# A change to a kernel

A Trainium2 kernel in Tile. Each change is traced through the code before it is run; then its result is given, and at the end why.

## The reference

~~~python
import jax, jax.numpy as jnp
from jax import lax
import numpy as np
D_MODEL = 1024
BATCH = 1
SEQ = 1024
DEPTH = 1
EXPAND = 2
D_MIX = EXPAND * D_MODEL
HEAD_DIM = 64
D_SSD = D_MIX // 2
D_SB = D_MIX - D_SSD
N_SSD_HEADS = D_SSD // HEAD_DIM
N_SB_HEADS = D_SB // HEAD_DIM
SSD_GROUPS = 2
SSD_STATE = 128
CONV_WIDTH = 4
D_CONV = D_SSD + 2 * SSD_GROUPS * SSD_STATE
SSD_CHUNK = 128
SB_BLOCK = 128
D_FF = -(-8 * D_MODEL // (3 * 256)) * 256
N_MOD = 6
EPS = 1e-6
IN_SPLITS = [int(s) for s in np.cumsum([D_SSD, D_CONV, N_SSD_HEADS, D_SB, D_SB])]
D_IN_PROJ = IN_SPLITS[-1] + D_SB
kernel_name = "hymba_ssd_stickbreaking_adaln_block"
def rms_norm(x, w):
    xf = x.astype(jnp.float32)
    y = xf * lax.rsqrt(jnp.mean(xf * xf, axis=-1, keepdims=True) + EPS)
    return (y * w.astype(jnp.float32)).astype(x.dtype)
def causal_depthwise_conv(u, w, b):
    out = lax.conv_general_dilated(
        u, w[:, None, :], window_strides=(1,), padding=[(CONV_WIDTH - 1, 0)],
        dimension_numbers=("NWC", "WIO", "NWC"), feature_group_count=u.shape[-1])
    return out + b
def ssd_chunked(x, dt, a, b_mat, c_mat):
    bsz, seq, n_heads, p = x.shape
    g, n = b_mat.shape[2], b_mat.shape[3]
    e = n_heads // g
    nc, t = seq // SSD_CHUNK, SSD_CHUNK
    xg = (x * dt[..., None]).reshape(bsz, nc, t, g, e, p)
    a_dt = jnp.moveaxis((a * dt).reshape(bsz, nc, t, g, e), 2, -1)
    a_cs = jnp.cumsum(a_dt, axis=-1)
    bm = b_mat.reshape(bsz, nc, t, g, n)
    cm = c_mat.reshape(bsz, nc, t, g, n)
    idx = jnp.arange(t)
    causal = idx[:, None] >= idx[None, :]
    seg = a_cs[..., :, None] - a_cs[..., None, :]
    decay = jnp.exp(jnp.where(causal, seg, -jnp.inf))
    scores = jnp.einsum("bclgn,bcsgn->bcgls", cm, bm)
    y_diag = jnp.einsum("bcgls,bcgels,bcsgep->bclgep", scores, decay, xg)
    decay_states = jnp.exp(a_cs[..., -1:] - a_cs)
    states = jnp.einsum("bclgn,bcgel,bclgep->bcgepn", bm, decay_states, xg)
    chunk_decay = jnp.exp(a_cs[..., -1])
    def step(carry, inp):
        st, dec = inp
        return carry * dec[..., None, None] + st, carry
    init = jnp.zeros_like(states[:, 0])
    _, prev_states = lax.scan(step, init, (jnp.moveaxis(states, 1, 0), jnp.moveaxis(chunk_decay, 1, 0)))
    prev_states = jnp.moveaxis(prev_states, 0, 1)
    y_off = jnp.einsum("bclgn,bcgepn,bcgel->bclgep", cm, prev_states, jnp.exp(a_cs))
    return (y_diag + y_off).reshape(bsz, seq, n_heads, p)
def ssd_mixer(z, xbc, dt_raw, conv_w, conv_b, dt_bias, a_log, d_skip, norm_w):
    bsz, seq, _ = z.shape
    f32 = jnp.float32
    xbc = jax.nn.silu(causal_depthwise_conv(xbc, conv_w, conv_b)).astype(f32)
    xs = xbc[..., :D_SSD]
    bm = xbc[..., D_SSD:D_SSD + SSD_GROUPS * SSD_STATE].reshape(bsz, seq, SSD_GROUPS, SSD_STATE)
    cm = xbc[..., D_SSD + SSD_GROUPS * SSD_STATE:].reshape(bsz, seq, SSD_GROUPS, SSD_STATE)
    xh = xs.reshape(bsz, seq, N_SSD_HEADS, HEAD_DIM)
    dt = jax.nn.softplus(dt_raw.astype(f32) + dt_bias.astype(f32))
    a = -jnp.exp(a_log.astype(f32))
    y = ssd_chunked(xh, dt, a, bm, cm) + d_skip.astype(f32)[:, None] * xh
    y = y.reshape(bsz, seq, D_SSD) * jax.nn.silu(z.astype(f32))
    yg = y.reshape(bsz, seq, SSD_GROUPS, D_SSD // SSD_GROUPS)
    yg = yg * lax.rsqrt(jnp.mean(yg * yg, axis=-1, keepdims=True) + EPS)
    return (yg.reshape(bsz, seq, D_SSD) * norm_w.astype(f32)).astype(z.dtype)
def stick_breaking_mixer(q, k, v, q_norm_w, k_norm_w):
    bsz, seq, _ = q.shape
    f32 = jnp.float32
    q = rms_norm(q.reshape(bsz, seq, N_SB_HEADS, HEAD_DIM), q_norm_w).astype(f32).transpose(0, 2, 1, 3)
    k = rms_norm(k.reshape(bsz, seq, N_SB_HEADS, HEAD_DIM), k_norm_w).astype(f32).transpose(0, 2, 1, 3)
    vh = v.reshape(bsz, seq, N_SB_HEADS, HEAD_DIM).astype(f32).transpose(0, 2, 1, 3)
    scale = HEAD_DIM ** -0.5
    outs = []
    for blk in range(seq // SB_BLOCK):
        start, end = blk * SB_BLOCK, (blk + 1) * SB_BLOCK
        qb, kp, vp = q[:, :, start:end], k[:, :, :end], vh[:, :, :end]
        logits = jnp.einsum("bhqd,bhkd->bhqk", qb, kp) * scale
        t_pos = start + jnp.arange(SB_BLOCK)
        s_pos = jnp.arange(end)
        strict = s_pos[None, :] < t_pos[:, None]
        log_rem = jnp.where(strict, jax.nn.log_sigmoid(-logits), 0.0)
        log_between = lax.cumsum(log_rem, axis=3, reverse=True) - log_rem
        weights = jnp.where(strict, jnp.exp(jax.nn.log_sigmoid(logits) + log_between), 0.0)
        outs.append(jnp.einsum("bhqk,bhkd->bhqd", weights, vp))
    o = jnp.concatenate(outs, axis=2)
    return o.transpose(0, 2, 1, 3).reshape(bsz, seq, D_SB).astype(v.dtype)
def setup_inputs(seed: int = 0) -> dict:
    key = jax.random.key(seed)
    ks = jax.random.split(key, 24)
    f32 = jnp.float32
    nrm = lambda k, shape, s: jax.random.normal(k, shape, f32) * s
    dt0 = jnp.exp(jax.random.uniform(ks[8], (DEPTH, N_SSD_HEADS), f32,
                                     float(np.log(1e-3)), float(np.log(1e-1))))
    dt_bias = dt0 + jnp.log(-jnp.expm1(-dt0))
    return {
        "x": nrm(ks[0], (BATCH, SEQ, D_MODEL), 1.0),
        "c": nrm(ks[1], (BATCH, D_MODEL), 1.0),
        "w_ada": nrm(ks[2], (DEPTH, D_MODEL, N_MOD * D_MODEL), 0.5 * D_MODEL ** -0.5),
        "b_ada": nrm(ks[3], (DEPTH, N_MOD * D_MODEL), 0.01),
        "norm1_w": 1.0 + nrm(ks[4], (DEPTH, D_MODEL), 0.02),
        "w_in": nrm(ks[5], (DEPTH, D_MODEL, D_IN_PROJ), D_MODEL ** -0.5),
        "conv_w": nrm(ks[6], (DEPTH, CONV_WIDTH, D_CONV), CONV_WIDTH ** -0.5),
        "conv_b": nrm(ks[7], (DEPTH, D_CONV), 0.01),
        "dt_bias": dt_bias,
        "a_log": jnp.log(jax.random.uniform(ks[9], (DEPTH, N_SSD_HEADS), f32, 1.0, 16.0)),
        "d_skip": 1.0 + nrm(ks[10], (DEPTH, N_SSD_HEADS), 0.02),
        "ssd_norm_w": 1.0 + nrm(ks[11], (DEPTH, D_SSD), 0.02),
        "q_norm_w": 1.0 + nrm(ks[12], (DEPTH, HEAD_DIM), 0.02),
        "k_norm_w": 1.0 + nrm(ks[13], (DEPTH, HEAD_DIM), 0.02),
        "w_out": nrm(ks[14], (DEPTH, D_MIX, D_MODEL), D_MIX ** -0.5),
        "norm2_w": 1.0 + nrm(ks[15], (DEPTH, D_MODEL), 0.02),
        "w_gate": nrm(ks[16], (DEPTH, D_MODEL, D_FF), D_MODEL ** -0.5),
        "w_up": nrm(ks[17], (DEPTH, D_MODEL, D_FF), D_MODEL ** -0.5),
        "w_down": nrm(ks[18], (DEPTH, D_FF, D_MODEL), D_FF ** -0.5),
    }
def reference(x, c, w_ada, b_ada, norm1_w, w_in, conv_w, conv_b, dt_bias, a_log, d_skip,
              ssd_norm_w, q_norm_w, k_norm_w, w_out, norm2_w, w_gate, w_up, w_down):
    cond = jax.nn.silu(c)
    for layer in range(DEPTH):
        mod = (cond @ w_ada[layer] + b_ada[layer])[:, None, :]
        sh1, sc1, g1, sh2, sc2, g2 = jnp.split(mod, N_MOD, axis=-1)
        h = rms_norm(x, norm1_w[layer]) * (1.0 + sc1) + sh1
        proj = h @ w_in[layer]
        z, xbc, dt_raw, q, k, v = jnp.split(proj, IN_SPLITS, axis=-1)
        y_ssd = ssd_mixer(z, xbc, dt_raw, conv_w[layer], conv_b[layer], dt_bias[layer],
                          a_log[layer], d_skip[layer], ssd_norm_w[layer])
        y_sb = stick_breaking_mixer(q, k, v, q_norm_w[layer], k_norm_w[layer])
        mix = jnp.concatenate([y_ssd, y_sb], axis=-1) @ w_out[layer]
        x = x + g1 * mix
        h = rms_norm(x, norm2_w[layer]) * (1.0 + sc2) + sh2
        ffn = (jax.nn.silu(h @ w_gate[layer]) * (h @ w_up[layer])) @ w_down[layer]
        x = x + g2 * ffn
    return x
_drawn_inputs = setup_inputs
def setup_inputs(seed=0):
    import zlib
    import numpy as np
    out = dict(_drawn_inputs(seed))
    spreads = {}
    factors = {'b_ada': 4.602,
     'norm1_w': 8.0,
     'conv_b': 47.218,
     'd_skip': 64.0,
     'ssd_norm_w': 24.376,
     'q_norm_w': 8.0,
     'k_norm_w': 8.0,
     'norm2_w': 8.0}
    for name, (base, spread) in spreads.items():
        noise = np.random.default_rng([zlib.crc32(name.encode()), seed]).standard_normal(out[name].shape)
        drawn = base * np.exp(spread * noise) if base else spread * noise
        out[name] = __import__('jax').numpy.asarray(drawn.astype(out[name].dtype))
    for name, factor in factors.items():
        out[name] = (out[name] * factor).astype(out[name].dtype)
    return out
~~~

## The kernel

This version passes the check below. Parts that the changes do not touch are left out, as marked.

~~~python
from contextlib import ExitStack
import concourse.bass as bass
import concourse.tile as tile
from concourse import mybir
from concourse.masks import make_identity
F32 = mybir.dt.float32
F32R = mybir.dt.float32r
I32 = mybir.dt.int32
AF = mybir.ActivationFunctionType
ALU = mybir.AluOpType
PSUM = bass.MemoryType.PSUM
DRAM = bass.MemoryType.DRAM
P = 128
S = 1024
D = 1024
KT = D // P
TB = S // P
H = 16
HD = 64
NG = 2
DFF = 2816
NFF = DFF // P
EPS = 1e-6
RSQRT_MAGIC = 1597463007.0
def build(tc, t, dbg=None, stop=None):
# ... lines 26 to 28 left out
    st = ExitStack()
    chain = {"on": False, "last": None, "dve": None}
    def after(inst, earlier):
        tc.add_manual_dep(inst.ins, earlier.ins.name,
                          mybir.DependencyInfo(mybir.DependencyClass.NoSync, mybir.DependencyReason.DATA),
                          reason="issue order")
    def link(inst):
        if chain["on"]:
            if chain["last"] is not None:
                after(inst, chain["last"])
            chain["last"] = inst
    def mm(out, lhsT, rhs, start, stop):
        link(nc.tensor.matmul(out, lhsT, rhs, start=start, stop=stop))
    def tr(out, in_):
        link(nc.tensor.transpose(out=out, in_=in_, identity=ident))
    def mm3(out, sh, sl, mh, ml, start, stop):
        mm(out, sh, mh, start, False)
        mm(out, sh, ml, False, False)
        mm(out, sl, mh, False, stop)
    def f32(ap):
        return ap.bitcast(F32)
    def lo_of(lo, src, hi):
        return nc.vector.tensor_tensor(out=lo, in0=src, in1=f32(hi), op=ALU.subtract)
    x_d = t["x"][0]
    w_ada = t["w_ada"][0]
# ... lines 54 to 56 left out
    def kview(w, c0, n):
        return w[:, c0:c0 + n].rearrange("(k p) c -> p k c", p=P)
    const = st.enter_context(tc.tile_pool(name="const", bufs=1))
    dram = st.enter_context(tc.tile_pool(name="dram", bufs=1, space=DRAM))
    xbc_s = dram.tile([NG, 6, P, S], F32, name="xbc_s")
    csT_s = dram.tile([P, P], F32, name="csT_s")
    yssd_s = dram.tile([TB, P, KT, P], F32, name="yssd_s")
    ysb_s = dram.tile([TB, 2, 2, HD, KT, P], F32, name="ysb_s")
    ident = const.tile([P, P], F32, name="ident")
    make_identity(nc, ident)
    ones = const.tile([P, P], F32, name="ones")
    nc.gpsimd.memset(ones, 1.0)
    tri = const.tile([P, P], F32, name="tri")
    nc.gpsimd.affine_select(out=tri, in_=ones, compare_op=ALU.is_ge, fill=0.0, base=0,
                            pattern=[[1, P]], channel_multiplier=-1)
    sfx = const.tile([P, P], F32, name="sfx")
    nc.gpsimd.affine_select(out=sfx, in_=ones, compare_op=ALU.is_ge, fill=0.0, base=-1,
                            pattern=[[-1, P]], channel_multiplier=1)
    cols0 = const.tile([P, 80], F32, name="cols0")
    cols1 = const.tile([P, 62], F32, name="cols1")
# ... lines 77 to 80 left out
    cond = const.tile([P, KT], F32, name="cond")
    modT = const.tile([P, 16], F32, name="modT")
    sc2 = const.tile([P, KT], F32, name="sc2")
    yssq = const.tile([P, NG * TB], F32, name="yssq")
    sh2 = modT[:, 0:8]
    tiny = st.enter_context(tc.tile_pool(name="tiny", bufs=2))
    def rsqrt(n, src, scale, tag, eng=None):
        e = eng or nc.vector
        v = tiny.tile([P, n], F32, tag=tag + "v", name="rs_v")
        y = tiny.tile([P, n], F32, tag=tag + "y", name="rs_y")
        u = tiny.tile([P, n], F32, tag=tag + "u", name="rs_u")
        e.tensor_scalar(out=v, in0=src, scalar1=scale, scalar2=EPS, op0=ALU.mult, op1=ALU.add)
        e.tensor_scalar(out=y.bitcast(I32), in0=v.bitcast(I32), scalar1=-0.5, scalar2=RSQRT_MAGIC,
                        op0=ALU.mult, op1=ALU.add)
        for _ in range(3):
            e.tensor_tensor(out=u, in0=y, in1=y, op=ALU.mult)
            if eng is None:
                e.scalar_tensor_tensor(out=u, in0=u, scalar=-0.5, in1=v, op0=ALU.mult, op1=ALU.mult)
                e.scalar_tensor_tensor(out=y, in0=u, scalar=1.5, in1=y, op0=ALU.add, op1=ALU.mult)
# ... lines 100 to 104 left out
    def ada_acc(pool, j, acctag, accbufs, rawtag, rawbufs, rawpool=None):
        c0 = 2 * D + 512 * j
        acc = pool.tile([P, 512], F32, tag=acctag, bufs=accbufs, name="acc")
        for k in range(KT):
            raw = (rawpool or pool).tile([P, 512], F32, tag=rawtag, bufs=rawbufs, name="adaraw")
            dma(out=raw, in_=w_ada[k * P:(k + 1) * P, c0:c0 + 512])
            if k == 0:
                nc.vector.tensor_scalar(out=acc, in0=raw, scalar1=cond[:, 0:1], scalar2=None, op0=ALU.mult)
            else:
                nc.vector.scalar_tensor_tensor(out=acc, in0=raw, scalar=cond[:, k:k + 1], in1=acc,
                                               op0=ALU.mult, op1=ALU.add)
        return acc
    def ada_rows(acc, gate, j, ps):
        mm(ps, ones, acc, True, True)
        g = gate[:, j * 512:(j + 1) * 512]
        nc.vector.tensor_tensor(out=g, in0=g, in1=ps, op=ALU.add)
    apool = st.enter_context(tc.tile_pool(name="apool", bufs=16))
    def page(name):
        return apool.tile([P, S], F32R, tag="page", name=name)
# ... lines 124 to 127 left out
    psz = ssd.enter_context(tc.tile_pool(name="psz", bufs=2, space=PSUM))
    pss = ssd.enter_context(tc.tile_pool(name="pss", bufs=2, space=PSUM))
    xwp = xw.enter_context(tc.tile_pool(name="xwp", bufs=3, side="right"))
    psx = xw.enter_context(tc.tile_pool(name="psx", bufs=2, space=PSUM, side="right"))
    xw_tiles = {}
    pcount = [0]
    def ps(name, tag=None):
        pcount[0] += 1
        return pss.tile([P, 512], F32, tag=tag or "ab"[pcount[0] & 1], name=name)
    def load_x_weights(g, b, compute=True):
        fb = [4 * g, 4 * g + 1, 4 * g + 2, 4 * g + 3, 8 + g, 10 + g][b]
        c0 = D + fb * P
        raw = xwp.tile([P, KT, P], F32, tag="xraw", bufs=2, name="xraw")
        hi = xwp.tile([P, KT, P], F32R, tag="xhi", name="xhi")
        lo = xwp.tile([P, KT, P], F32R, tag="xlo", name="xlo")
        dma(out=raw, in_=kview(w_in, c0, P))
        xw_tiles[g, b] = (hi, lo, fb)
        def split():
            for k2 in range(0, KT, 4):
                s = slice(k2, k2 + 4)
                nc.scalar.copy(hi[:, s], raw[:, s])
                lo_of(lo[:, s], raw[:, s], hi[:, s])
        if not compute:
            return split
        split()
    with tc.tile_pool(name="start", bufs=1) as sp:
        rows0 = sp.tile([80, P], F32, name="rows0")
# ... lines 155 to 159 left out
        xt = [sp.tile([P, D], F32, name=f"xt{i}") for i in range(TB)]
        for i in range(TB):
            dma(out=xt[i], in_=x_d[i * P:(i + 1) * P, :])
        rows1 = sp.tile([62, P], F32, name="rows1")
# ... lines 164 to 169 left out
        for j in range(4):
            rs = []
            for k4 in range(0, KT, 4):
                r = sp.tile([P, 4, 2, 256], F32, tag="ada_raw", bufs=5, name="ada_raw")
# ... lines 174 to 177 left out
            if j == 0:
                splits = [load_x_weights(0, 4, False), load_x_weights(0, 5, False)]
        for rows, n, cols in ((rows0, 80, cols0), (rows1, 62, cols1)):
            pt = ps("pt0")
            nc.tensor.transpose(out=pt[:, :n], in_=rows, identity=ident[:n, :n])
            nc.vector.tensor_copy(cols, pt[:, :n])
        nc.vector.tensor_scalar(out=qnw, in0=qnw, scalar1=HD ** -0.5, scalar2=None, op0=ALU.mult)
        nc.scalar.activation(cond, cols0[:, 0:8], AF.Silu)
        ssq = sp.tile([P, TB], F32, name="ssq")
        for i in range(0, TB, 4):
            for ii in range(i, i + 4):
                junk = sp.tile([P, D], F32, tag="junk", name="junk")
# ... lines 190 to 196 left out
        for j in range(4):
            pc = ps("pc")[:, 0:4]
            acc = sp.tile([P, 512], F32, tag="acc", bufs=2, name="acc")
            nc.vector.tensor_scalar(out=acc, in0=ada_raw[j][0][:, 0], scalar1=cond[:, 0:1], scalar2=None, op0=ALU.mult)
            for k in range(1, KT):
                nc.vector.scalar_tensor_tensor(out=acc, in0=ada_raw[j][k // 4][:, k % 4], scalar=cond[:, k:k + 1], in1=acc,
# ... lines 203 to 205 left out
            shc = sp.tile([P, 2], F32, tag="shc", bufs=4, name="shc")
            scc = sp.tile([P, 2], F32, tag="scc", bufs=4, name="scc")
# ... lines 208 to 211 left out
            for kk in range(2):
                k = 2 * j + kk
                for half in range(2):
# ... lines 215 to 219 left out
                    hf = sp.tile([P, 512], F32, tag="hf", bufs=3, name="hf")
                    nc.scalar.activation(hf, pt, AF.Identity, scale=scc[:, kk:kk + 1], bias=shc[:, kk:kk + 1])
                    nc.scalar.copy(hh[k][:, s], hf)
                    lo_of(hl[k][:, s], hf, hh[k][:, s])
# ... lines 224 to 229 left out
    def x_matmuls(g, bs):
        res = {}
        for b in bs:
            for half in range(2):
                if len(bs) > 1 and b == bs[1]:
                    res[b, half] = psz.tile([P, 512], F32, tag="pz", name="pz")
                else:
                    res[b, half] = psx.tile([P, 512], F32, tag="px", name="px")
        def one(b, half, k):
            hi, lo, _ = xw_tiles[g, b]
            s = slice(half * 512, half * 512 + 512)
            mm3(res[b, half], hi[:, k], lo[:, k], hh[k][:, s], hl[k][:, s], k == 0, k == KT - 1)
# ... lines 242 to 251 left out
    def x_block(g, bs):
        res = x_matmuls(g, bs)
        for b in bs:
            fb = xw_tiles[g, b][2]
            u = xwp.tile([P, S + 3], F32, tag="xu", bufs=2, name="xu")
# ... lines 257 to 259 left out
            v = xwp.tile([P, S], F32, tag="xv", bufs=2, name="xv")
            nc.gpsimd.tensor_scalar(out=v, in0=u[:, 0:S], scalar1=convw[:, fb:fb + 1],
                                    scalar2=convb[:, fb:fb + 1], op0=ALU.mult, op1=ALU.add)
            for j in range(1, 4):
                nc.vector.scalar_tensor_tensor(out=v, in0=u[:, j:j + S], scalar=convw[:, 12 * j + fb:12 * j + fb + 1],
                                               in1=v, op0=ALU.mult, op1=ALU.add)
            nc.scalar.activation(v, v, AF.Silu)
            dma(out=xbc_s[g, b], in_=v)
    x_block(0, (4, 5))
    zp = ssd.enter_context(tc.tile_pool(name="zp", bufs=1))
    dtp = ssd.enter_context(tc.tile_pool(name="dtp", bufs=1))
    dtx = ExitStack()
    dtt = dtx.enter_context(tc.tile_pool(name="dtt", bufs=1))
    CH = TB * H
    dtw = dtt.tile([P, KT, H], F32, name="dtw")
    dma(out=dtw, in_=kview(w_in, 2560, H))
    dtw2 = dtt.tile([P, KT, 2 * H], F32R, name="dtw2")
    nc.scalar.copy(dtw2[:, :, 0:H], dtw)
    lo_of(dtw2[:, :, H:], dtw, dtw2[:, :, 0:H])
    dtu = dtt.tile([2 * H, S], F32, name="dtu")
    for half in range(2):
        s = slice(half * 512, half * 512 + 512)
        pu = ps("pu")
        for k in range(KT):
            mm(pu[0:2 * H, :], dtw2[:, k], hh[k][:, s], k == 0, False)
            mm(pu[0:2 * H, :], dtw2[:, k], hl[k][:, s], False, k == KT - 1)
        nc.scalar.copy(dtu[:, s], pu[0:2 * H, :])
    sel = dtt.tile([2 * H, H], F32, name="sel")
    nc.vector.tensor_tensor(out=sel, in0=ident[0:2 * H, 0:H], in1=ident[0:2 * H, H:2 * H], op=ALU.add)
    pd = ps("pd")
    for c in range(TB):
        mm(pd[:, c * H:(c + 1) * H], dtu[:, c * P:(c + 1) * P], sel, True, True)
    bc16 = dtp.tile([P, 3, H], F32, name="bc16")
    for i, n in enumerate(("dt_bias", "a_log", "d_skip")):
        dma(out=bc16[:, i], in_=t[n].broadcast_to([P, H]))
    dskip = bc16[:, 2]
    def pos_exp(out, x, n, tag):
        a = dtt.tile([P, n], F32, tag="pe_a", name="pe_a")
        nc.scalar.activation(out, x, AF.Sigmoid)
        nc.scalar.activation(a, x, AF.Sigmoid, scale=-1.0)
        nc.vector.reciprocal(a, a)
        nc.vector.tensor_tensor(out=out, in0=out, in1=a, op=ALU.mult)
    av = dtt.tile([P, H], F32, name="av")
    pos_exp(av, bc16[:, 1], H, "a")
    dtv = dtp.tile([P, CH], F32, name="dtv")
    dd = dtt.tile([P, CH], F32, name="dd")
    d3 = lambda ap: ap.rearrange("p (c h) -> p c h", h=H)
    bcc = lambda ap: ap.unsqueeze(1).to_broadcast([P, TB, H])
    nc.vector.tensor_tensor(out=d3(dd), in0=d3(pd[:, 0:CH]), in1=bcc(bc16[:, 0]), op=ALU.add)
    ab = dtt.tile([P, CH], F32, name="ab")
    nc.vector.scalar_tensor_tensor(out=ab, in0=dd, scalar=-1.0, in1=dd, op0=ALU.mult, op1=ALU.min)
    ee = dtt.tile([P, CH], F32, name="ee")
    pos_exp(ee, ab, CH, "e")
    ts_ = dtt.tile([P, CH], F32, name="ts_")
    nc.vector.tensor_scalar(out=ts_, in0=ee, scalar1=2.0, scalar2=None, op0=ALU.add)
    nc.vector.reciprocal(ts_, ts_)
    nc.vector.tensor_tensor(out=ee, in0=ee, in1=ts_, op=ALU.mult)
    s2 = dtt.tile([P, CH], F32, name="s2")
    nc.vector.tensor_tensor(out=s2, in0=ee, in1=ee, op=ALU.mult)
    nc.vector.tensor_scalar(out=ts_, in0=s2, scalar1=2.0 / 17, scalar2=2.0 / 15, op0=ALU.mult, op1=ALU.add)
    for m in (13, 11, 9, 7, 5, 3, 1):
        nc.vector.tensor_tensor(out=ts_, in0=ts_, in1=s2, op=ALU.mult)
        nc.vector.tensor_scalar(out=ts_, in0=ts_, scalar1=2.0 / m, scalar2=None, op0=ALU.add)
    nc.vector.tensor_tensor(out=ts_, in0=ts_, in1=ee, op=ALU.mult)
    nc.vector.scalar_tensor_tensor(out=dtv, in0=dd, scalar=0.0, in1=ts_, op0=ALU.max, op1=ALU.add)
    adt = dtt.tile([P, CH], F32, name="adt")
    nc.vector.scalar_tensor_tensor(out=d3(adt), in0=d3(dtv), scalar=-1.0, in1=bcc(av), op0=ALU.mult, op1=ALU.mult)
    pcs = ps("pcs")
    mm(pcs[:, 0:CH], tri, adt, True, True)
    mm(pcs[:, CH:2 * CH], sfx, adt, True, True)
    mm(pcs[:, 2 * CH:3 * CH], ones, adt, True, True)
    cs = dtp.tile([P, CH], F32, name="cs")
    nc.vector.tensor_copy(cs, pcs[:, 0:CH])
    ex3 = dtp.tile([P, 3 * CH], F32, name="ex3")
    pos_exp(ex3, pcs[:, 0:3 * CH], 3 * CH, "x")
    ecs, edec, etot = ex3[:, 0:CH], ex3[:, CH:2 * CH], ex3[:, 2 * CH:]
    ptc = ps("ptc")
    nc.tensor.transpose(out=ptc[:, 0:CH], in_=cs, identity=ident)
    csT = dtt.tile([P, CH], F32, name="csT")
    nc.scalar.copy(csT, ptc[:, 0:CH])
    dma(out=csT_s, in_=csT)
    csT_rows = csT_s.rearrange("(o r) l -> o (r l)", o=1)
    dtx.close()
    accs = {}
    def ada_cols(j, acc, pc):
        for i in range(4):
            mm(pc[:, i:i + 1], acc[:, i * P:(i + 1) * P], ones[:, 0:1], True, True)
        nc.vector.tensor_tensor(out=modT[:, 4 * j - 8:4 * j - 4], in0=pc[:, 0:4],
                                in1=badaT[:, 16 + 4 * j:20 + 4 * j], op=ALU.add)
    for b in range(4):
        load_x_weights(0, b)
        x_block(0, (b,))
        if b:
            ada_cols(b + 1, accs[b + 1], ps("pc_"))
        accs[b + 2] = ada_acc(dtp, b + 2, "adacc", 1, "adraw", 2)
    if "xbc" in dbg:
        for b in (4, 5, 0, 1, 2, 3):
            load_x_weights(1, b)
            x_block(1, (b,))
        dma(out=dbg["xbc"], in_=xbc_s)
    if stop == "xbc":
        ssd.close(); xw.close(); st.close(); return
    sq = ssd.enter_context(tc.tile_pool(name="sq", bufs=2, reuse_waits="tile"))
    def load_z_weights(g):
        res = []
        for k in range(KT):
            raw = zp.tile([P, 512], F32, tag="zraw", bufs=3, name="zraw")
            w = zp.tile([P, 2, 512], F32R, tag="zw", bufs=8, name="zw")
            dma(out=raw, in_=w_in[k * P:(k + 1) * P, g * 512:(g + 1) * 512])
            nc.scalar.copy(w[:, 0], raw)
            lo_of(w[:, 1], raw, w[:, 0])
            res.append(w)
        return res
    def h8(ap):
        return ap.rearrange("p (h d) -> p h d", d=HD)
    def hb(col):
        return col.unsqueeze(2).to_broadcast([P, 8, HD])
    def ssd_front(g, c, prev):
        hc = slice(c * H + g * 8, c * H + g * 8 + 8)
        xc = sq.tile([P, 6, P], F32, tag="xc", bufs=2, name="xc")
        dma(out=xc, in_=xbc_s[g, :, :, c * P:(c + 1) * P].rearrange("b p t -> p b t"))
        BT, CT = xc[:, 4], xc[:, 5]
        pt = ps("pt", "a")
        nc.tensor.transpose(out=pt[:, 0:P], in_=BT, identity=ident)
        mm(pt[:, P:2 * P], BT, CT, True, True)
        btok = sq.tile([P, P], F32, tag="btok", name="btok")
        nc.scalar.copy(btok, pt[:, 0:P])
        scT = sq.tile([P, P], F32, tag="scT", name="scT")
        nc.vector.tensor_tensor(out=scT, in0=pt[:, P:2 * P], in1=tri, op=ALU.mult)
        px = ps("px_t", "a")
        for i in range(4):
            nc.tensor.transpose(out=px[:, i * P:(i + 1) * P], in_=xc[:, i], identity=ident)
        xdt = sq.tile([P, 512], F32, tag="xdt", name="xdt")
        nc.vector.tensor_tensor(out=h8(xdt), in0=h8(px), in1=hb(dtv[:, hc]), op=ALU.mult)
        yy = sq.tile([P, 512], F32, tag="yy", bufs=4, name="yy")
        nc.vector.tensor_tensor(out=h8(yy), in0=h8(px), in1=hb(dskip[:, g * 8:g * 8 + 8]), op=ALU.mult)
        if c + 1 < TB:
            xdd = sq.tile([P, 512], F32, tag="xdd", bufs=1, name="xdd")
            nc.vector.tensor_tensor(out=h8(xdd), in0=h8(xdt), in1=hb(edec[:, hc]), op=ALU.mult)
        if prev is not None:
            pyo = ps("pyo", "b")
            mm(pyo, CT, prev, True, True)
            yo = sq.tile([P, 512], F32, tag="yo", bufs=1, name="yo")
            nc.vector.tensor_tensor(out=h8(yo), in0=h8(pyo), in1=hb(ecs[:, hc]), op=ALU.mult)
            nc.vector.tensor_tensor(out=yy, in0=yy, in1=yo, op=ALU.add)
        new = None
        if c + 1 < TB:
            pst = ps("pst", "b")
            mm(pst, btok, xdd, True, True)
            new = sq.tile([P, 512], F32, tag="state", name="state")
            if prev is None:
                nc.scalar.copy(new, pst)
            else:
                nc.vector.tensor_tensor(out=h8(new), in0=h8(prev), in1=hb(etot[:, hc]), op=ALU.mult)
                nc.vector.tensor_tensor(out=new, in0=new, in1=pst, op=ALU.add)
        return scT, xdt, yy, new
    def ssd_diag(g, c, scT, xdt, yy):
        pyd = ps("pyd", "b")
        for q in range(2):
            seg = sq.tile([P, 4, P], F32, tag="seg", bufs=3, name="seg")
            r0 = (c * H + g * 8 + q * 4) * P
            dma(out=seg.rearrange("p h l -> p (h l)"), in_=csT_rows[:, r0:r0 + 4 * P].broadcast_to([P, 4 * P]))
            for i in range(4):
                col = c * H + g * 8 + q * 4 + i
                nc.scalar.activation(seg[:, i], seg[:, i], AF.Relu, scale=-1.0, bias=cs[:, col:col + 1])
            nc.scalar.activation(seg, seg, AF.Exp, scale=-1.0)
            nc.vector.tensor_tensor(out=seg, in0=seg, in1=scT.unsqueeze(1).to_broadcast([P, 4, P]), op=ALU.mult)
            for i in range(4):
                hs = slice((q * 4 + i) * HD, (q * 4 + i + 1) * HD)
                mm(pyd[:, hs], seg[:, i], xdt[:, hs], True, True)
        nc.vector.tensor_tensor(out=yy, in0=yy, in1=pyd, op=ALU.add)
    def ssd_gate(g, c, zw, yy):
        tok = slice(c * P, (c + 1) * P)
        pz = psz.tile([P, 512], F32, tag="pz", name="pz")
        for k in range(KT):
            mm3(pz, hh[k][:, tok], hl[k][:, tok], zw[k][:, 0], zw[k][:, 1], k == 0, k == KT - 1)
        sz = sq.tile([P, 512], F32, tag="sz", bufs=2, name="sz")
        nc.scalar.activation(sz, pz, AF.Silu)
        nc.vector.tensor_tensor(out=yy, in0=yy, in1=sz, op=ALU.mult)
        nc.scalar.activation(sz, yy, AF.Square, accum_out=yssq[:, g * TB + c:g * TB + c + 1])
        pyt = ps("pyt", "a")
        for i in range(4):
            nc.tensor.transpose(out=pyt[:, i * P:(i + 1) * P], in_=yy[:, i * P:(i + 1) * P], identity=ident)
        yt = sq.tile([P, 4, P], F32, tag="yt", bufs=1, name="yt")
        nc.scalar.copy(yt.rearrange("p a b -> p (a b)"), pyt)
        dma(out=yssd_s[c, :, 4 * g:4 * g + 4], in_=yt)
    def ssd_group(g):
        zw = load_z_weights(g)
        prev = None
        for c in range(0, TB, SC):
            part = []
            for cc in range(c, c + SC):
                part.append(ssd_front(g, cc, prev))
                prev = part[-1][3]
            for n, (scT, xdt, yy, _) in enumerate(part):
                ssd_diag(g, c + n, scT, xdt, yy)
            for n, (scT, xdt, yy, _) in enumerate(part):
                ssd_gate(g, c + n, zw, yy)
    SC = 1
    ssd_group(0)
    for b in (4, 5, 0, 1, 2, 3):
        load_x_weights(1, b)
        x_block(1, (b,))
        if b == 4:
            ada_cols(5, accs[5], ps("pc_"))
            nc.vector.scalar_tensor_tensor(out=sc2, in0=modT[:, 8:16], scalar=1.0, in1=n2T, op0=ALU.add, op1=ALU.mult)
    xw.close()
    aw = ExitStack()
    apw = aw.enter_context(tc.tile_pool(name="apw", bufs=1, side="right"))
    psp = aw.enter_context(tc.tile_pool(name="psp", bufs=2, side="right", space=PSUM))
    NP = H // 2
    SLOT0, CL, FL0, FL, FT0, LAG, LAGS, LAGQ, SHIFT = 150, 0.5, 0.0, 0.5, 0.2, 2, 0.1, 0.2, 0.0
    NQS = 4
    w_pages, kp_t, qs_t, v_t = {}, {}, {}, {}
    w_raw = {}
    def qkv_load(p, k):
        raw = w_raw[p, k] = apw.tile([P, 3, P], F32, tag="wraw", bufs=5, name="wraw")
        src = w_in[k * P:(k + 1) * P, 2576:5648].rearrange("p (a c) -> p a c", c=D)[:, :, p * P:(p + 1) * P]
        dma(out=raw, in_=src)
    def qkv_split(p, k):
        rf = w_raw[p, k].rearrange("p a c -> p (a c)")
        w = apw.tile([P, 2, 3 * P], F32R, tag="wp", bufs=9, name="wp")
        nc.gpsimd.tensor_scalar(out=w[:, 0], in0=rf, scalar1=1.0, scalar2=0.0, op0=ALU.mult, op1=ALU.add)
        inst = lo_of(w[:, 1], rf, w[:, 0])
        if chain["dve"] is not None:
            after(inst, chain["dve"])
        w_pages[p, k] = w
    def qkv_weight(p, n):
        if n >= 8:
            qkv_split(p, n - 8)
        if 3 <= n < 11:
            qkv_load(p, n - 3)
    for n in range(3, 16):
        qkv_weight(0, n)
    ssd_group(1)
    if "yssd" in dbg:
        dma(out=dbg["yssd"], in_=yssd_s)
        dma(out=dbg["dt"], in_=dtv)
    ssd.close()
    if stop == "yssd":
        aw.close(); st.close(); return
    at = ExitStack()
    def apool_(name, bufs=1, **kw):
        return at.enter_context(tc.tile_pool(name=name, bufs=bufs, reuse_waits="tile", **kw))
    apq, ap1, ap2 = apool_("apq"), apool_("ap1"), apool_("ap2", 2)
    psq = apool_("psq", 1, space=PSUM)
# ... lines 506 to 508 left out
    qs_tiles = [apq.tile([P, 2, 2, 256], F32R, name=f"qs{i}") for i in range(NQS)]
# ... lines 510 to 512 left out
    pr_tiles = [ap1.tile([P, S + 4], F32, name=f"pr{i}") for i in range(2)]
    for q in pr_tiles:
        nc.gpsimd.memset(q[:, S:S + 1], 0.0)
    idz = ap1.tile([P, S], F32, name="idz")
    nc.gpsimd.memset(idz[:, 0:S - P], 0.0)
    nc.gpsimd.tensor_copy(idz[:, S - P:], ident)
    def qkv_unit(p, u):
        if u == 0:
            for hd in range(2):
                kp_t[p, hd] = apq.tile([P, S], F32R, tag="kp", bufs=4, name="kp")
        raw = apw.tile([P, 2, 384], F32, tag="qkraw", bufs=4, name="qkraw")
        vt = apq.tile([P, 2, 2, P], F32R, tag="vt", bufs=8, name="vt")
        v_t[p, u] = vt
        for t2 in range(2):
            pp = psp.tile([P, 512], F32, tag="pp", name="pp")
# ... lines 528 to 535 left out
            nc.gpsimd.tensor_scalar(out=vt[:, t2, :, 0:HD], in0=rv, scalar1=1.0, scalar2=0.0,
                                    op0=ALU.mult, op1=ALU.add)
            nc.vector.tensor_tensor(out=vt[:, t2, :, HD:], in0=rv, in1=f32(vt)[:, t2, :, 0:HD], op=ALU.subtract)
            if t2 == 0:
                yield
        r4 = raw[:, :, 0:256].rearrange("p t (a d) -> p t a d", d=HD)
        sqv = apw.tile([P, 2, 4, HD], F32, tag="sqv", bufs=1, name="sqv")
        nc.scalar.activation(sqv.rearrange("p t a d -> p t (a d)"), raw[:, :, 0:256], AF.Square)
        red = tiny.tile([P, 8], F32, tag="qkred", name="qkred")
# ... lines 545 to 548 left out
        for t2 in range(2):
            inst = nc.vector.tensor_tensor(out=r4[:, t2], in0=r4[:, t2],
                                           in1=r[:, t2].unsqueeze(2).to_broadcast([P, 4, HD]), op=ALU.mult)
            if chain["dve"] is not None:
                after(inst, chain["dve"])
        yield
        pq = psq.tile([P, 512], F32, tag="pq", name="pq")
# ... lines 556 to 561 left out
        for hd in range(2):
            own = slice(hd * HD, hd * HD + HD)
            oth = slice(HD - hd * HD, 2 * HD - hd * HD)
            kp = kp_t[p, hd]
            nc.scalar.activation(qs[own, hd, 0], pq[own, 0:256], AF.Copy, scale=qnw[own])
            nc.scalar.activation(kp[own, tok], pq[own, 256:512], AF.Copy, scale=knw[own])
            nc.scalar.activation(qs[oth, hd, 0], pq[own, 0:256], AF.Copy, scale=qnw[own])
            nc.vector.scalar_tensor_tensor(out=qs[own, hd, 1], in0=pq[own, 0:256], scalar=qnw[own],
                                           in1=f32(qs)[own, hd, 0], op0=ALU.mult, op1=ALU.subtract)
            nc.vector.scalar_tensor_tensor(out=kp[oth, tok], in0=pq[own, 256:512], scalar=knw[own],
                                           in1=f32(kp)[own, tok], op0=ALU.mult, op1=ALU.subtract)
    def chunks(n):
        if n <= 512:
            return [(0, n)]
        a = (n // 2 + P - 1) // P * P
        return [(a, n), (0, a)]
    pr_n = [0]
    class Step:
        def __init__(self, p, i, hd):
            self.p, self.i, self.hd, self.ws, self.wts, self.pa = p, i, hd, [], [], None
            self.parts = [(qb, c) for qb in (2 * i, 2 * i + 1) for c in chunks((qb + 1) * P)]
        def logits(self, m):
# ... lines 584 to 586 left out
            if m == 0 or self.parts[m - 1][0] != qb:
                self.be = ap2.tile([P, S], F32, tag="be", bufs=4, name="be")
# ... lines 589 to 592 left out
            pl = psl.tile([P, 512], F32, tag="pl", name="pl")
            for h in range(2):
                mm(pl[:, 0:c1 - c0], qs_t[p, i][:, hd, h, qc], kp[:, c0:c1], h == 0, h == 1)
            nc.scalar.activation(pr[:, c0:c1], pl[:, 0:c1 - c0], AF.Sigmoid, scale=-1.0)
            nc.scalar.activation(be[:, c0:c1], pl[:, 0:c1 - c0], AF.Sigmoid)
            if m + 1 == len(self.parts) or self.parts[m + 1][0] != qb:
# ... lines 599 to 603 left out
        def turn(self, jp):
            i, ws = self.i, self.ws
            pt = pst_.tile([P, 512], F32, tag="pt", name="ptw")
# ... lines 607 to 614 left out
            wh = ap2.tile([P, 512], F32R, tag="wth", bufs=3, name="wth")
            wl = ap2.tile([P, 512], F32R, tag="wtl", bufs=3, name="wtl")
# ... lines 617 to 619 left out
        def sums(self, jp):
            p, i, hd = self.p, self.i, self.hd
            if jp == 0:
                self.pa = psa.tile([P, 512], F32, tag="pa", name="pa")
            pa = self.pa
            wh, wl = self.wts[jp]
            for j in (2 * jp, 2 * jp + 1):
# ... lines 627 to 629 left out
                else:
                    o, c = pa[:, P:256], slice(256, 384)
                mm(o, sv, wh[:, c], j == 0, False)
                mm(o, sv, wl[:, c], False, j == 2 * i + 1)
            if jp == i:
                yt = ap2.tile([P, 2, P], F32, tag="yth", bufs=2, name="yth")
# ... lines 636 to 640 left out
    slot_len = [x / sum(slot_len) for x in slot_len]
    turned, state = [], {"step": None, "t": 0.0}
    def attention_atoms(p, drain=False):
        res = []
        def summed():
            s, jp = turned.pop(0)
            s.sums(jp)
        def turn(s, jp):
            s.turn(jp)
            turned.append((s, jp))
        for n in range(8 + drain):
            d, t0 = (slot_len[n] if n < 8 else 0.1), state["t"]
            old, s = state["step"], None
            if n < 8:
                s = Step(p, *steps[n])
                for m in range(len(s.parts)):
                    res.append((t0 + d * (FL0 + FL * m / len(s.parts)), lambda s=s, m=m: s.logits(m)))
            if old is not None:
                for jp in range(old.i + 1):
                    at0 = t0 + d * (FT0 + (1 - FT0) * jp / (old.i + 1))
                    res.append((at0, lambda s=old, jp=jp: turn(s, jp)))
                    res.append((at0 + 1e-6, lambda: summed() if len(turned) > LAG else None))
            state["step"], state["t"] = s, t0 + d
        if drain:
# ... lines 665 to 667 left out
    def unit_atoms(p, u):
        g = qkv_unit(p, u)
        d = (NP - 1 + SHIFT) / (4 * (NP - 1))
        t0 = (4 * (p - 1) + u) * d
        res = []
        for n in range(16):
            res.append((t0 + d * n / 16, lambda: next(g, None)))
            if u == 3 and p + 1 < NP:
                res.append((t0 + d * n / 16 + 1e-6, lambda n=n: qkv_weight(p + 1, n)))
        res.append((t0 + d + LAGS, lambda: next(g, None)))
        res.append((t0 + d + LAGQ, lambda: next(g, None), "unit"))
        return res
    for u in range(4):
# ... lines 681 to 695 left out
    op1 = ou.enter_context(tc.tile_pool(name="op1", bufs=2, side="right"))
    pso = ou.enter_context(tc.tile_pool(name="pso", bufs=2, side="right", space=PSUM))
    for a in atoms[end:]:
        a[1]()
    chain["on"] = False
    if "ysb" in dbg:
        dma(out=dbg["ysb"], in_=ysb_s)
    if stop == "ysb":
        at.close(); ou.close(); st.close(); return
    def out_weights(part, ct, k, w):
        raw = op1.tile([P, 512], F32, tag="oraw", bufs=3, name="oraw")
        dma(out=raw, in_=w_out[part * D + k * P:part * D + (k + 1) * P, ct * 512:ct * 512 + 512])
        if part == 0:
            nc.scalar.activation(w[:, 0:512], raw, AF.Copy, scale=ssdnT[:, k:k + 1])
            nc.vector.scalar_tensor_tensor(out=w[:, 512:], in0=raw, scalar=ssdnT[:, k:k + 1],
                                           in1=f32(w)[:, 0:512], op0=ALU.mult, op1=ALU.subtract)
        else:
            nc.scalar.copy(w[:, 0:512], raw)
            lo_of(w[:, 512:], raw, w[:, 0:512])
        return w
    def y_tiles():
        raw = op1.tile([P, KT, P], F32, tag="yraw", bufs=2, name="yraw")
        hi = op1.tile([P, KT, P], F32R, tag="yhi", name="yhi")
        lo = op1.tile([P, KT, P], F32R, tag="ylo", name="ylo")
        return raw, hi, lo
    def out_mm(hi, lo, w, ct, ks=range(KT)):
        po = pso.tile([P, 512], F32, tag="po", name="po")
        for k in ks:
            mm3(po, hi[:, k], lo[:, k], w[ct, k][:, 0:512], w[ct, k][:, 512:], k == ks[0], k == ks[-1])
        return po
    x1 = [None] * TB
    wa = {}
    def out_a(ct):
        for i in range(TB):
            raw, hi, lo = y_tiles()
            dma(out=raw, in_=yssd_s[i])
            nc.scalar.copy(hi, raw)
            lo_of(lo, raw, hi)
            if ct == 0:
                x1[i] = apool.tile([P, D], F32, tag="page", name="x1")
            xo = x1[i][:, ct * 512:ct * 512 + 512]
            nc.scalar.activation(xo, out_mm(hi, lo, wa, ct, range(0, 4)), AF.Copy, scale=yr[:, i:i + 1])
            nc.vector.scalar_tensor_tensor(out=xo, in0=out_mm(hi, lo, wa, ct, range(4, 8)),
                                           scalar=yr[:, TB + i:TB + i + 1], in1=xo, op0=ALU.mult, op1=ALU.add)
# ... lines 740 to 744 left out
    pg2 = st.enter_context(tc.tile_pool(name="pg2", bufs=8))
    def page2(name):
        return pg2.tile([P, S], F32R, tag="page2", name=name)
# ... lines 748 to 750 left out
    psr = st.enter_context(tc.tile_pool(name="psr", bufs=2, space=PSUM))
    psg = st.enter_context(tc.tile_pool(name="psg", bufs=4, space=PSUM))
    ou2 = ExitStack()
    opp = ou2.enter_context(tc.tile_pool(name="opp", bufs=1))
    g1b = opp.tile([P, D], F32, name="g1b")
    dma(out=g1b, in_=t["b_ada"][:, 2 * D:3 * D].broadcast_to([P, D]))
    wb = {}
    for ct in range(2):
        for k in range(KT):
            wb[ct, k] = out_weights(1, ct, k, opp.tile([P, S], F32R, name=f"wb{ct}{k}"))
    for j in range(2):
        acc = ada_acc(opp, j, "xt", 1, "oraw", 3, op1)
        ada_rows(acc, g1b, j, psr.tile([P, 512], F32, tag="pr", name="pc2"))
    h2h = [page(f"h2h{k}") for k in range(KT)]
    h2l = [page2(f"h2l{k}") for k in range(KT)]
    for i in range(TB):
        raw, hi, lo = y_tiles()
        rb = op1.tile([P, KT, P], F32, tag="yraw", bufs=2, name="rb")
        xt = opp.tile([P, D], F32, tag="xt", bufs=1, name="xt2")
# ... lines 770 to 784 left out
        h = opp.tile([P, D], F32, tag="hn", bufs=1, name="hn")
        ssq = tiny.tile([P, 1], F32, tag="n2ssq", name="n2ssq")
        nc.scalar.activation(h, x1[i], AF.Square, accum_out=ssq)
        r = rsqrt(1, ssq, 1.0 / D, "n2")
        nc.vector.tensor_scalar(out=h, in0=x1[i], scalar1=r, scalar2=None, op0=ALU.mult)
        for k4 in range(0, KT, 4):
            pt = psr.tile([P, 512], F32, tag="pr", name="pt2")
            for k in range(k4, k4 + 4):
                nc.tensor.transpose(out=pt[:, (k - k4) * P:(k - k4 + 1) * P], in_=h[:, k * P:(k + 1) * P], identity=ident)
            for k in range(k4, k4 + 4):
                hf = opp.tile([P, P], F32, tag="hf2", bufs=2, name="hf2")
                nc.scalar.activation(hf, pt[:, (k - k4) * P:(k - k4 + 1) * P], AF.Identity, scale=sc2[:, k:k + 1],
                                     bias=sh2[:, k:k + 1])
                nc.vector.tensor_copy(h2h[k][:, tok], hf)
                lo_of(h2l[k][:, tok], hf, h2h[k][:, tok])
# ... lines 800 to 802 left out
    pso = ff2.enter_context(tc.tile_pool(name="psd", bufs=2, space=PSUM, side="right"))
    fp2 = ff2.enter_context(tc.tile_pool(name="fp2", bufs=2, reuse_waits="tile"))
    g2b = fp2.tile([P, D], F32, bufs=1, name="g2b")
    dma(out=g2b, in_=t["b_ada"][:, 5 * D:6 * D].broadcast_to([P, D]))
    a_t = {}
    def gate_up(f):
        hi = fp2.tile([P, KT, 2, P], F32R, tag="ghi", name="ghi")
        lo = fp2.tile([P, KT, 2, P], F32R, tag="glo", name="glo")
        for k4 in range(0, KT, 4):
            raw = fp2.tile([P, 4, 2, P], F32, tag="graw", bufs=2, name="graw")
# ... lines 813 to 817 left out
        for half in range(2):
            s = slice(half * 512, half * 512 + 512)
            pg = psg.tile([P, 512], F32, tag="gu", name="pg")
            pu = psg.tile([P, 512], F32, tag="gu", name="pu")
# ... lines 822 to 824 left out
            sg = fp2.tile([P, 512], F32, tag="sg", bufs=2, name="sg")
            nc.scalar.activation(sg, pg, AF.Silu)
            nc.vector.tensor_tensor(out=sg, in0=sg, in1=pu, op=ALU.mult)
            ah = fp2.tile([P, 512], F32R, tag="ah", bufs=9, name="ah")
            al = fp2.tile([P, 512], F32R, tag="al", bufs=9, name="al")
# ... lines 830 to 832 left out
    def down(fs, last):
        for ct in range(2):
            cs_ = slice(ct * 512, ct * 512 + 512)
            wd = []
            for f in fs:
                raw = fp2.tile([P, 512], F32, tag="draw", bufs=2, name="draw")
                w = fp2.tile([P, 2, 512], F32R, tag="dw", bufs=5, name="dw")
# ... lines 840 to 844 left out
            for i in range(TB):
                po = pso.tile([P, 512], F32, tag="po", name="pdn")
# ... lines 847 to 850 left out
                nc.vector.tensor_tensor(out=x1[i][:, cs_], in0=x1[i][:, cs_], in1=po, op=ALU.add)
                if last:
                    dma(out=t["out"][0, i * P:(i + 1) * P, cs_], in_=x1[i][:, cs_])
    groups = [list(range(f, min(f + 4, NFF))) for f in range(0, NFF, 4)]
    for fs in groups:
        for f in fs:
            gate_up(f)
            if f < 2:
                acc = ada_acc(fp2, 6 + f, "sg", 2, "draw", 2)
                ada_rows(acc, g2b, f, pso.tile([P, 512], F32, tag="po", name="pc3"))
        down(fs, fs is groups[-1])
    ff2.close()
    st.close()
_INS = ["x", "c", "w_ada", "b_ada", "norm1_w", "w_in", "conv_w", "conv_b", "dt_bias", "a_log", "d_skip",
        "ssd_norm_w", "q_norm_w", "k_norm_w", "w_out", "norm2_w", "w_gate", "w_up", "w_down"]
def kernel(**inputs):
    import numpy as np
    import concourse.bacc as bacc
    from concourse.bass_utils import run_bass_kernel_spmd
    nc = bacc.Bacc("TRN2", target_bir_lowering=False, num_devices=1)
    arrays, t = {}, {}
    for name in _INS:
        a = np.ascontiguousarray(inputs[name])
        arrays[f"in_{name}_dram"] = a
        t[name] = nc.dram_tensor(f"in_{name}_dram", a.shape, mybir.dt.from_np(a.dtype), kind="ExternalInput").ap()
    t["out"] = nc.dram_tensor("out_0_dram", (1, S, D), F32, kind="ExternalOutput").ap()
# ... lines 877 to 881 left out
~~~

## The check

Each version is built for the chip and then run in the instruction-level simulator with its race detector on. The run must end, and the outputs must be finite and agree with the reference within bounds. A version can fail by a data race, a semaphore race, a deadlock, NaN or inf, wrong values, a read of memory that it has not written, or a refusal by the build. The simulator fills memory that was never written with NaN and refuses most reads of bytes that still belong to an earlier tile. Tile gives a tile its slot at its first write; tiles of one tag take their slots in the order in which the code first writes them, while other ready work may be reordered; a deadlock over slots is found when the kernel is built.

## Change 1, to the kernel above

~~~diff
--- before.py
+++ after.py
@@ -328,8 +328,10 @@
     mm(pcs[:, 0:CH], tri, adt, True, True)
     mm(pcs[:, CH:2 * CH], sfx, adt, True, True)
     mm(pcs[:, 2 * CH:3 * CH], ones, adt, True, True)
-    cs = dtp.tile([P, CH], F32, name="cs")
+    cs = dtt.tile([P, CH], F32, name="cs")
     nc.vector.tensor_copy(cs, pcs[:, 0:CH])
+    ncs = dtp.tile([P, CH], F32, name="ncs")
+    nc.vector.tensor_scalar(out=ncs, in0=cs, scalar1=-1.0, scalar2=None, op0=ALU.mult)
     ex3 = dtp.tile([P, 3 * CH], F32, name="ex3")
     pos_exp(ex3, pcs[:, 0:3 * CH], 3 * CH, "x")
     ecs, edec, etot = ex3[:, 0:CH], ex3[:, CH:2 * CH], ex3[:, 2 * CH:]
@@ -413,6 +415,13 @@
                 nc.vector.tensor_tensor(out=h8(new), in0=h8(prev), in1=hb(etot[:, hc]), op=ALU.mult)
                 nc.vector.tensor_tensor(out=new, in0=new, in1=pst, op=ALU.add)
         return scT, xdt, yy, new
+    act = {"kind": None, "last": None, "before": None}
+    def act_order(kind, inst):
+        if kind != act["kind"]:
+            act["kind"], act["before"] = kind, act["last"]
+        if act["before"] is not None:
+            after(inst, act["before"])
+        act["last"] = inst
     def ssd_diag(g, c, scT, xdt, yy):
         pyd = ps("pyd", "b")
         for q in range(2):
@@ -421,9 +430,9 @@
             dma(out=seg.rearrange("p h l -> p (h l)"), in_=csT_rows[:, r0:r0 + 4 * P].broadcast_to([P, 4 * P]))
             for i in range(4):
                 col = c * H + g * 8 + q * 4 + i
-                nc.scalar.activation(seg[:, i], seg[:, i], AF.Relu, scale=-1.0, bias=cs[:, col:col + 1])
-            nc.scalar.activation(seg, seg, AF.Exp, scale=-1.0)
-            nc.vector.tensor_tensor(out=seg, in0=seg, in1=scT.unsqueeze(1).to_broadcast([P, 4, P]), op=ALU.mult)
+                act_order("exp", nc.scalar.activation(seg[:, i], seg[:, i], AF.Exp, bias=ncs[:, col:col + 1]))
+            nc.vector.scalar_tensor_tensor(out=seg, in0=seg, scalar=1.0, in1=scT.unsqueeze(1).to_broadcast([P, 4, P]),
+                                           op0=ALU.min, op1=ALU.mult)
             for i in range(4):
                 hs = slice((q * 4 + i) * HD, (q * 4 + i + 1) * HD)
                 mm(pyd[:, hs], seg[:, i], xdt[:, hs], True, True)
@@ -434,7 +443,7 @@
         for k in range(KT):
             mm3(pz, hh[k][:, tok], hl[k][:, tok], zw[k][:, 0], zw[k][:, 1], k == 0, k == KT - 1)
         sz = sq.tile([P, 512], F32, tag="sz", bufs=2, name="sz")
-        nc.scalar.activation(sz, pz, AF.Silu)
+        act_order("silu", nc.scalar.activation(sz, pz, AF.Silu))
         nc.vector.tensor_tensor(out=yy, in0=yy, in1=sz, op=ALU.mult)
         nc.scalar.activation(sz, yy, AF.Square, accum_out=yssq[:, g * TB + c:g * TB + c + 1])
         pyt = ps("pyt", "a")
@@ -455,7 +464,7 @@
                 ssd_diag(g, c + n, scT, xdt, yy)
             for n, (scT, xdt, yy, _) in enumerate(part):
                 ssd_gate(g, c + n, zw, yy)
-    SC = 1
+    SC = 2
     ssd_group(0)
     for b in (4, 5, 0, 1, 2, 3):
         load_x_weights(1, b)
~~~

### Trace

1. Hunks in order.
 - Hunk 1: `cs` moves from pool `dtp` to `dtt`; a new `ncs` [128,128] F32 in `dtp` holds -`cs`, written on the Vector engine.
 - Hunk 2: a dict `act` and helper `act_order` add NoSync edges between ScalarE instructions.
 - Hunk 3: in `ssd_diag`, Relu plus one wide Exp become four Exps per `seg` with bias `ncs`; the multiply by `scT` becomes `scalar_tensor_tensor` with min 1.0, then mult.
 - Hunk 4: the gate Silu is registered with `act_order`.
 - Hunk 5: `SC` goes from 1 to 2, so two fronts, two diags and two gates run per trip. Tags involved include `scT`, `xdt`, `yy`, `state`, `seg`, `sz`, `xc`, PSUM "a", "b", `pz`.

2. `cs` lifetime. Is any read of `cs` left after `dtx.close()`? Its readers are the new `ncs` multiply and `nc.tensor.transpose(out=ptc[:, 0:CH], in_=cs, identity=ident)`, both before the close. The later reader, `bias=cs[:, col:col + 1]`, is gone. `cs_` in `down` is another name. `ncs` sits in `dtp`, entered on `ssd`, which closes after `ssd_group(1)`. Both groups find `ncs` written in full, 128 columns, and the largest `col` is 7*16+8+4+3 = 127. Closed.

3. Space. `dtp` trades 512 bytes for 512 bytes. `dtt` gains 512 bytes per partition. Its printed tiles are about 11 KiB: `dtw` 512, `dtw2` 1024, `dtu` 4096, `pe_a` 1536, eight 512-byte tiles and small ones. It closes before `sq` opens, and `sq` holds about 40 KiB with `xwp` still open. The peak is not at `dtt`.

4. Operand legality. The Exp reads and writes SBUF with a [128,1] F32 bias, a form ScalarE takes. The `scalar_tensor_tensor` has `seg` [128,4,128] and `scT` broadcast to the same shape, all starting at partition 0, with an immediate scalar. No PSUM operand is involved. Legal.

5. `act_order` by hand. Trip c=0: front 0, front 1, then diag 0 and diag 1 issue 16 Exps. The first sets kind "exp", with `before` None. The gates then issue two Silus; the first sets `before` to the sixteenth Exp, and both depend on it. Trip c=2: 16 Exps with `before` equal to Silu 1. Trip c=6 repeats with Silu 5. Group 1 begins with `before` equal to Silu 7 of group 0. Every edge points to an earlier instruction of the same engine.

6. Can these edges close a cycle with slots? `seg` has 3 slots and four are written per trip: the fourth waits for the first, which is released by the matmuls of diag 0, q=0. Those need that seg's Exps and `xdt`, `scT`, not any Silu of the same trip. Silu 0 needs `pz`, whose 2 slots are freed by Silus of the former trip. `sz` has 2 slots and is freed by Square and the multiply. No edge points forward in code order.

7. Slots with SC=2. `scT` and `xdt` have 2 slots: fronts 0 and 1 fill them, and front 2 waits for diag 0, which is earlier in code. `yy` has 4, at most 2 live per trip plus the next two. `state`: front 0 writes slot 0, front 1 reads it and writes slot 1, front 2 reads slot 1 and reuses slot 0, whose readers (the `pyo` matmul and the `etot` multiply of front 1) are earlier. At c=7 `new` is None and no `state` is written. PSUM "b" is taken by `pst`, `pyo`, `pst`, then `pyd`, each drained by its own vector or scalar read before a later need. `pyd` of diag 0 drains with `yy + pyd`, before `pyd` of the next trip. "a" is alike. No deadlock is visible.

8. Values on the kept triangle. `seg[s,h,l]` is loaded with the cumulative sum at l, and the new Exp gives exp(cs[l] - cs[s]). The old code gave exp(-relu(cs[s] - cs[l])), which equals it wherever l >= s, since `adt` is never positive and `cs` falls with l. Min with 1.0 touches only rounding there. `scT` is masked by `tri`, zero where l < s. Kept values agree.

9. What does Exp produce where l < s? The argument is cs[l] - cs[s], the positive sum of |a|·dt from l+1 to s. Previously the Relu made it zero, so Exp saw only non-positive arguments. Now nothing bounds the argument before `AF.Exp`.

10. How large is it? `norm1_w` is scaled by 8, so `h` has rms near 8, and with w_in of spread D^-0.5 the raw dt has spread about 8. `dt_bias` lies near -7 to -2.3. Softplus then averages roughly 1.7, so over 127 steps dt sums to about 200. `a_log` is the log of a uniform value in 1 to 16, so |a| is at least 1. For s=127, l=0 the argument is about 200 for the gentlest head and near 3000 for the steepest. F32 exp overflows above about 88.7. So the Exp writes +inf into `seg` in essentially every head and chunk, first at c=0 of group 0.

11. Does the inf survive to the output? `op0=ALU.min` with 1.0 turns inf into 1.0, and 1.0 times the zero of `scT` is 0. No inf times 0 is formed, since min comes first. The matmul sees finite numbers, so the output would be finite and right. The failure therefore depends on whether a non-finite intermediate counts. The failure listed for NaN or inf includes one met on the way, and the instruction that writes it is the Exp itself, ahead of the min. The Trainium skill states that a function's special results cover infinite inputs and that high inputs fall into a saturation cubic; it does not say what Exp's high saturation value is.

12. Precision and races. The min/mult reads `seg` after all four Exps through tile dependences; the matmuls follow. The edges added are only extra orders. Nothing else opens.

13. Weighing. Lifetime, slots, order, legality and final values close. The one open finding is the unbounded Exp, which writes inf into SBUF on every schedule; the removed Relu was what kept it finite. Min repairs the data but comes one instruction later. If intermediates are judged, the first failure is inf at the first `ssd_diag`; if only outputs are judged, the version passes. The forecast leans to the former.

Verdict before the run: it produces NaN or inf (chance of passing: 37 in 100).

### Result

The version produced NaN or inf.

~~~text
NonfiniteError: dt.float32@seg_1211_set:[[512, 128], [1, 128]]_acted has 6944 nonfinite elements, 42.3828125%
~~~

## Trying a fix

Steps 9 and 10 found it: the unclamped Exp overflows. The 6944 nonfinite elements, 42.3828125% of one 128 by 128 head slice of `seg`, fit inside the 8128 entries with l < s. The repair must bound the argument before `AF.Exp`; the later min cannot.

~~~diff
--- before.py
+++ after.py
@@ -431,5 +431,7 @@
             for i in range(4):
                 col = c * H + g * 8 + q * 4 + i
-                act_order("exp", nc.scalar.activation(seg[:, i], seg[:, i], AF.Exp, bias=ncs[:, col:col + 1]))
+                nc.vector.tensor_scalar(out=seg[:, i], in0=seg[:, i], scalar1=ncs[:, col:col + 1], scalar2=0.0,
+                                        op0=ALU.add, op1=ALU.min)
+            act_order("exp", nc.scalar.activation(seg, seg, AF.Exp))
             nc.vector.scalar_tensor_tensor(out=seg, in0=seg, scalar=1.0, in1=scT.unsqueeze(1).to_broadcast([P, 4, P]),
                                            op0=ALU.min, op1=ALU.mult)
~~~

The Vector engine forms cs[l] - cs[s] and caps it at zero, so Exp gives values from 0 to 1, and entries with l < s become 1 before the zero of `scT`. No tile or byte is added, and `ncs` outlives both groups. The added Vector step sits between the load and the Exp and points forward only. What remains is a fault of `SC = 2` or of the order edges that the first error hid; the slot count found none. Chance of passing: 88 in 100.

The patched version passed the check.

The pass confirms that bounding the argument before `AF.Exp` is enough, and that `SC = 2` and the `act_order` edges pass beside it; the patched version was not run on a chip. The patch cures the fault for the check. It gives up the bias folded into the Exp, adds four Vector steps per `seg`, and leaves `op0=ALU.min` with 1.0 no more than a guard against rounding. No run tested the `act_order` edges alone.

## Why change 1 failed

The rule comes from the message: a nonfinite value that an activation writes fails the version, even where a later instruction removes it before the output. Before the change, `AF.Relu` of cs[s] - cs[l], followed by Exp with `scale=-1.0`, kept every Exp argument at or below zero. By the code's arithmetic, the later min turns inf into 1 and the zero of `scT` removes it, so a chip run would likely be unharmed (not run).

On a chip. Only the checker objects to this; by the code and the pages no harm to the result on a chip follows (not run).

The trace in hindsight. Step 9 decided it, asking what Exp produces where l < s; step 10 supplied the size and step 11 the order of min after Exp, and these hold. Recounted: 16 Exps per trip in the failing version, largest `col` 127, `sq` at 40960 bytes, `dtt` about 11 KiB. The result settles the doubt of steps 11 and 13, whether a nonfinite intermediate counts: it does. It also shows that the simulator's Exp does not saturate to a finite value here, left open in step 11. The message does not tell group or chunk, so the "first at c=0 of group 0" of step 10 stays unconfirmed. The patched version kept `SC = 2` and the order edges and passed, which agrees with steps 5 to 7.

To carry over. When a clamp before an exponential is moved to after it, bound the argument over the masked region too, since this check rejects an inf in an intermediate tile even if a later min and a zero mask remove it.
